# A change to a kernel

A Trainium2 kernel in Tile. Each change is traced through the code before it is run; then its result is given, and at the end why.

## The inputs

From the reference program:

~~~python
D_MODEL = 2048
BATCH = 1
SEQ = 256
DEPTH = 1
D_MIX = D_MODEL
D_FOX = D_MIX // 2
D_HGRN = D_MIX - D_FOX
FOX_HEADS = 8
FOX_HEAD_DIM = D_FOX // FOX_HEADS
HGRN_EXPAND = 128
HGRN_HEADS = D_HGRN // HGRN_EXPAND
HGRN_DV = D_HGRN // HGRN_HEADS
D_FF = 5632
CONV_WIDTH = 3
PLE_DIM = 256
Q_BLOCK = 128
CHUNK = 64
EPS = 1e-6
OFF_FOX_K = D_FOX
OFF_FOX_V = 2 * D_FOX
OFF_FOX_F = 3 * D_FOX
OFF_HG_Q = OFF_FOX_F + FOX_HEADS
OFF_HG_F = OFF_HG_Q + D_HGRN
OFF_HG_I = OFF_HG_F + D_HGRN
OFF_HG_G = OFF_HG_I + D_HGRN
N_IN = OFF_HG_G + D_HGRN
kernel_name = 'fox_hgrn2_parallel_hybrid_block'
_drawn_inputs = setup_inputs
def setup_inputs(seed: int = 0) -> dict:
    key = jax.random.key(seed)
    ks = jax.random.split(key, 20)
    f32 = jnp.float32
    def nrm(k, shape, fan_in):
        return jax.random.normal(k, shape, f32) * fan_in ** -0.5
    def gain(k, shape):
        return 1.0 + 0.01 * jax.random.normal(k, shape, f32)
    return {
        'x': jax.random.normal(ks[0], (BATCH, SEQ, D_MODEL), f32),
        'p': jax.random.normal(ks[1], (DEPTH, BATCH, SEQ, PLE_DIM), f32),
        'g_mix_pre': gain(ks[2], (DEPTH, D_MODEL)),
        'w_in': nrm(ks[3], (DEPTH, D_MODEL, N_IN), D_MODEL),
        'b_fox_f': jax.random.uniform(ks[4], (DEPTH, FOX_HEADS), f32, minval=1.0, maxval=4.0),
        'w_hgrn_lb': 0.1 * jax.random.normal(ks[5], (DEPTH, D_HGRN), f32),
        'g_hgrn_out': gain(ks[6], (DEPTH, HGRN_DV)),
        'w_out': nrm(ks[7], (DEPTH, D_MIX, D_MODEL), D_MIX),
        'g_mix_post': gain(ks[8], (DEPTH, D_MODEL)),
        'g_ffn_pre': gain(ks[9], (DEPTH, D_MODEL)),
        'w_up': nrm(ks[10], (DEPTH, D_MODEL, 2 * D_FF), D_MODEL),
        'conv_w': nrm(ks[11], (DEPTH, CONV_WIDTH, 2 * D_FF), CONV_WIDTH),
        'conv_b': 0.01 * jax.random.normal(ks[12], (DEPTH, 2 * D_FF), f32),
        'w_down': nrm(ks[13], (DEPTH, D_FF, D_MODEL), D_FF),
        'g_ffn_post': gain(ks[14], (DEPTH, D_MODEL)),
        'g_ple_in': gain(ks[15], (DEPTH, D_MODEL)),
        'w_ple_gate': nrm(ks[16], (DEPTH, D_MODEL, D_MODEL), D_MODEL),
        'w_ple_proj': nrm(ks[17], (DEPTH, PLE_DIM, D_MODEL), PLE_DIM),
        'g_ple_post': gain(ks[18], (DEPTH, D_MODEL)),
    }
def setup_inputs(seed=0):
    import zlib
    import numpy as np
    out = dict(_drawn_inputs(seed))
    spreads = {}
    factors = {'g_mix_pre': 3.495,
     'g_hgrn_out': 34.377,
     'g_mix_post': 35.768,
     'g_ffn_pre': 40.4,
     'conv_b': 41.867,
     'g_ffn_post': 184.293,
     'g_ple_in': 175.018,
     'g_ple_post': 200.0}
    for name, (base, spread) in spreads.items():
        noise = np.random.default_rng([zlib.crc32(name.encode()), seed]).standard_normal(out[name].shape)
        drawn = base * np.exp(spread * noise) if base else spread * noise
        out[name] = __import__('jax').numpy.asarray(drawn.astype(out[name].dtype))
    for name, factor in factors.items():
        out[name] = (out[name] * factor).astype(out[name].dtype)
    return out
~~~

## The kernel

This version passes the check below.

~~~python
import numpy as np
from contextlib import ExitStack
import concourse.bass as bass
import concourse.tile as tile
from concourse import mybir
from concourse._compat import with_exitstack
F32 = mybir.dt.float32
F32R = mybir.dt.float32r
I8 = mybir.dt.int8
AF = mybir.ActivationFunctionType
ALU = mybir.AluOpType
AX = mybir.AxisListType
P = 128
S = 256
D = 2048
KT = D // P
NH = 8
FF = 5632
NF = FF // P
PLE = 256
EPS = 1e-6
OFF_K = 1024
OFF_V = 2048
OFF_HQ = 3080
OFF_HF = 4104
OFF_HI = 5128
WPIECE = 1032
LEVELS = (1, 2, 4, 8, 16, 32, 64)
@with_exitstack
def block_kernel(ctx, tc, a, out):
    nc = tc.nc
    x_d = a["x"]
    w_in = a["w_in"][0]
    const = ctx.enter_context(tc.tile_pool(name="const", bufs=1))
    wp = ctx.enter_context(tc.tile_pool(name="wp", bufs=1))
    big = ctx.enter_context(tc.tile_pool(name="big", bufs=1))
    acc_p = ctx.enter_context(tc.tile_pool(name="acc", bufs=4, space=bass.MemoryType.PSUM))
    aux_p = ctx.enter_context(tc.tile_pool(name="aux", bufs=4, space=bass.MemoryType.PSUM))
    vT = const.tile([P, 57], F32, name="vT")
    nc.scalar.dma_start(vT, a["vec"])
    nc.scalar.preload_act_table_set("natural_log_exp_and_others")
    cnt = [0]
    def nm(s):
        cnt[0] += 1
        return f"{s}_{cnt[0]}"
    def acc():
        return acc_p.tile([P, 512], F32, tag="acc", name=nm("acc"))
    def aux():
        return aux_p.tile([P, 512], F32, tag="aux", name=nm("aux"))
    def f32(t):
        return t.bitcast(F32)
    def piece(src, parts=1, pool=None, bufs=3, before=None, into=None):
        k, w = src.shape[1:]
        n = k * w
        raw = wp.tile([P, WPIECE], F32, tag="raw", name=nm("raw"), bufs=4)
        pool = pool or wp
        hi, lo = into or (pool.tile([P, WPIECE], F32R, tag=h, name=nm(h), bufs=bufs) for h in ("hi", "lo"))
        for i in range(parts):
            r = slice(i * n // parts, (i + 1) * n // parts)
            ks = slice(i * k // parts, (i + 1) * k // parts)
            if before:
                before(i)
            nc.sync.dma_start(raw[:, r].rearrange("p (k c) -> p k c", c=w), src[:, ks, :])
            nc.scalar.copy(hi[:, r], raw[:, r])
            nc.vector.tensor_sub(lo[:, r], raw[:, r], f32(hi[:, r]))
        return tuple(t[:, :n].rearrange("p (k c) -> p k c", c=w) for t in (hi, lo))
    def load_late(dst, src):
        tc.keep_in_program_order(nc.sync.dma_start(dst, src))
    def mm3(ps, l, r, first, last):
        nc.tensor.matmul(ps, l[0], r[0], start=first, stop=False)
        nc.tensor.matmul(ps, l[0], r[1], start=False, stop=False)
        nc.tensor.matmul(ps, l[1], r[0], start=False, stop=last)
    def joined(dst, ps, pool, scale=None, bufs=1):
        t = pool.tile([P, S], F32, tag="half", name=nm("half"), bufs=bufs)
        nc.scalar.activation(t, ps[:, S:], AF.Copy, scale=1.0 if scale is None else scale)
        if scale is None:
            nc.vector.tensor_add(dst, ps[:, :S], t)
        else:
            nc.vector.scalar_tensor_tensor(dst, ps[:, :S], scale, t, ALU.mult, ALU.add)
    def k_tiles(w, k0, n, cols):
        return w[k0 * P : (k0 + n) * P, cols].rearrange("(k p) c -> p k c", p=P)
    def feat_tiles(w, col, act_t, pump=None, parts=1, first=None, alloc=None, nt=2):
        ps = [(alloc or acc)() for _ in range(nt)]
        g = 8 // nt
        for kk in range(KT // g):
            before = (lambda i: first(kk, i)) if first else None
            hi, lo = piece(k_tiles(w, kk * g, g, slice(col, col + nt * P)), parts, before=before)
            for k in range(g):
                kt = kk * g + k
                for n in range(nt):
                    f = slice(n * P, (n + 1) * P)
                    both = (ps[n], hi[:, k, f], act_t[2][:, kt, :])
                    cross = (ps[n][:, :S], lo[:, k, f], act_t[0][:, kt, :])
                    for o, l, r in (both, cross) if kt == 0 else (cross, both):
                        wide = r.shape[-1] > S
                        nc.tensor.matmul(o, l, r, start=kt == 0 and wide, stop=kt == KT - 1 and wide)
            if pump:
                pump()
        return ps
    def tok_chunk(w, col, act_t, kts, pump=None, lag=0, width=512, **kw):
        ps = [acc()[:, :width] for _ in range(2)]
        g = 1024 // width
        n = len(kts) // g
        pieces = []
        def part(i, t):
            tt = slice(t * P, (t + 1) * P)
            hi, lo = pieces[i]
            for k in range(g):
                kt = kts[g * i] + k
                mm3(
                    ps[t],
                    (act_t[0][:, kt, tt], act_t[1][:, kt, tt]),
                    (hi[:, k, :], lo[:, k, :]),
                    i == 0 and k == 0,
                    i == n - 1 and k == g - 1,
                )
        for i in range(n + lag):
            if i < n:
                pieces.append(piece(k_tiles(w, kts[g * i], g, slice(col, col + width)), **kw))
                part(i, 0)
            if i >= lag:
                part(i - lag, 1)
            if pump:
                pump()
        return ps
    ident = const.tile([P, P], F32, name="ident")
    nc.gpsimd.memset(ident, 0.0)
    nc.gpsimd.affine_select(
        out=ident, in_=ident, compare_op=ALU.not_equal, fill=1.0, base=0, pattern=[[-1, P]], channel_multiplier=1
    )
    ones = const.tile([P, 256], F32, name="ones")
    nc.gpsimd.memset(ones, 1.0)
    warm = aux()
    for _ in range(4):
        nc.tensor.matmul(warm[:, :S], ones[:, :P], ones, start=True, stop=True)
    mhalf = const.tile([P, 4], F32, name="mhalf")
    nc.gpsimd.memset(mhalf, -0.5)
    def rstd_of(dst, ss, n, width):
        nc.gpsimd.tensor_scalar(dst, ss, 1.0 / width, EPS, ALU.mult, ALU.add)
        nc.gpsimd.tensor_tensor(dst, dst, mhalf[:, :n], ALU.pow)
    def rstd_rows(dst, rstd):
        dg = const.tile([P, S], F32, tag="diag", name=nm("diag"))
        for t in range(2):
            nc.vector.tensor_scalar(dg[:, t * P : (t + 1) * P], ident, rstd[:, t : t + 1], None, ALU.mult)
        ps = aux()
        nc.tensor.matmul(ps[:, :S], ones[:, :P], dg, start=True, stop=True)
        nc.scalar.copy(dst, ps[:, :S])
    junk = const.tile([P, 512], F32, name="junk")
    g_mix, g_ffn, g_ple = (vT[:, i * KT : (i + 1) * KT] for i in range(3))
    g_o = vT[:, 56:57]
    def split_tile(name):
        parts = [big.tile([P, n, 2 * S], F32R, tag=tag, name=f"{name}_{tag}") for n, tag in ((12, "A"), (4, "B"))]
        class View:
            def __init__(self, c0, c1):
                self.cols = slice(c0, c1)
            def __getitem__(self, at):
                p, kt, c = at
                return parts[kt // 12][p, kt % 12, self.cols][:, c]
        return View(0, S), View(S, 2 * S), View(0, 2 * S)
    xT = split_tile("xT")
    rbc = const.tile([P, S], F32, tag="rbc", name="rbc_x")
    rst = const.tile([P, 2], F32, tag="rst", name="rst_x")
    def split_from(ps, g, hi, lo):
        nc.scalar.activation(hi, ps, AF.Copy, scale=g)
        nc.vector.scalar_tensor_tensor(lo, ps, g, f32(hi), ALU.mult, ALU.subtract)
    def rows_to_t(rows, k0, g, dst):
        for kt in (k0, k0 + 1):
            ps = aux()
            for t in range(2):
                nc.tensor.transpose(ps[:, t * P : (t + 1) * P], rows[:, t, kt * P : (kt + 1) * P], ident)
            split_from(ps[:, :S], g[:, kt : kt + 1], dst[0][:, kt, :], dst[1][:, kt, :])
    def sum_sq(dst, src):
        return nc.scalar.activation(junk[:, : src.free_size()], src, AF.Square, accum_out=dst)
    yp = ctx.enter_context(ExitStack())
    yT_pool = yp.enter_context(tc.tile_pool(name="yT", bufs=1))
    yT = tuple(yT_pool.tile([P, KT, S], F32R, name=n) for n in ("yT_hi", "yT_lo"))
    p1 = ctx.enter_context(ExitStack())
    pp = p1.enter_context(tc.tile_pool(name="p1", bufs=1))
    def scr(shape=None, name="s"):
        n = 512 if shape is None else int(np.prod(shape))
        t = pp.tile([P, 512], F32, tag="scr", name=nm(name), bufs=6)[:, :n]
        if shape is not None and len(shape) == 2:
            t = t.rearrange("p (a b) -> p a b", a=shape[0])
        return t
    def load_xt(ci, i):
        kt = ci * 2 + i
        x_ = scr((S,), name="xt")
        nc.sync.dma_start(x_, a["xT"][kt * P : (kt + 1) * P, :])
        split_from(x_, g_mix[:, kt : kt + 1], xT[0][:, kt, :], xT[1][:, kt, :])
    ssx = const.tile([P, 2, 4], F32, name="ssx")
    xrow = [pp.tile([P, 2, 1024], F32, tag=t, name=f"x_{t}") for t in ("v_h", "v_f")]
    def load_x(ci, i):
        t, c = divmod(ci, 4)
        x_ = xrow[t].rearrange("p a b -> p (a b)")[:, c * 512 : (c + 1) * 512]
        nc.sync.dma_start(x_, x_d[t * P : (t + 1) * P, c * 512 : (c + 1) * 512])
        sum_sq(ssx[:, t, c : c + 1], x_)
    def stats_x():
        sst = const.tile([P, 2], F32, tag="sst", name="sst_x")
        nc.vector.tensor_reduce(sst, ssx, axis=AX.X, op=ALU.add)
        rstd_of(rst, sst, 2, D)
        rstd_rows(rbc, rst)
    rst_x = rst
    masks = pp.tile([P, 1024], I8, name="masks")
    dmask = masks[:, 768:]
    keep = pp.tile([P, 512], F32, name="keep")
    nc.gpsimd.memset(keep, 1.0)
    nc.gpsimd.memset(keep.rearrange("p (n c) -> p n c", c=64)[:, :, 0:1], 0.0)
    tri = pp.tile([P, P], F32, name="tri")
    nc.gpsimd.affine_select(
        out=tri, in_=ones[:, :P], compare_op=ALU.is_ge, fill=0.0, base=0, pattern=[[1, P]], channel_multiplier=-1
    )
    lb = pp.tile([P, NH], F32, name="lb")
    oml = pp.tile([P, NH], F32, name="oml")
    wl = vT[:, 48:56]
    lbt = pp.tile([P, 3, NH], F32, name="lbt")
    nc.vector.tensor_sub(lbt[:, 0, :], wl, wl)
    nc.scalar.activation(lbt[:, 0, :], lbt[:, 0, :], AF.Exp)
    nc.vector.reciprocal(lbt[:, 1, :], lbt[:, 0, :])
    nc.vector.tensor_mul(lbt[:, 2, :], lbt[:, 0, :], lbt[:, 1, :])
    nc.vector.tensor_sub(lb, lbt[:, 2, :], lbt[:, 2, :])
    nc.vector.tensor_scalar(oml, lb, -1.0, 1.0, ALU.mult, ALU.add)
    sc = [pp.tile([P, 4, P], F32, name=f"sc{i}") for i in range(4)]
    for i in range(4):
        nc.gpsimd.memset(sc[i], 0.0)
    chk = [pp.tile([P, 4, 64], F32, name=f"chk{i}") for i in range(2)]
    for i in range(2):
        nc.gpsimd.memset(chk[i], 0.0)
    off = [pp.tile([P, 2, P], F32, name=f"off{i}") for i in range(4)]
    cb = pp.tile([P, NH, 3, P], F32, name="cb")
    c_tok = pp.tile([P, 2, NH], F32, name="c_tok")
    bfb = pp.tile([P, NH], F32, name="bfb")
    def pair_tile(tag, name, bufs):
        return pp.tile([P, 2, S], F32, tag=tag, name=nm(name), bufs=bufs)
    side = []
    quota = [0.0, 1.2]
    def pump():
        quota[0] += quota[1]
        n = int(quota[0])
        quota[0] -= n
        while n and side:
            try:
                next(side[0])
                n -= 1
            except StopIteration:
                side.pop(0)
    def log_sigmoid(dst, f, n):
        na = scr((n,), "na")
        nc.vector.scalar_tensor_tensor(na, f, -1.0, f, ALU.mult, ALU.min)
        nc.scalar.activation(na, na, AF.Exp)
        ln = scr((n,), "ln")
        nc.scalar.activation(ln, na, AF.Ln, bias=ones[:, 0:1])
        nc.vector.scalar_tensor_tensor(dst, f, 0.0, ln, ALU.min, ALU.subtract)
        return ln
    def hgrn_scores(pr, F, Q):
        fl = lambda t: t.rearrange("p h t -> p (h t)")
        Ff = fl(F)
        ls = scr(name="ls")
        L = log_sigmoid(ls, Ff, 512)
        xm = scr(name="xm")
        nc.vector.tensor_scalar(xm, Ff, -43.0, None, ALU.max)
        nc.scalar.activation(xm, xm, AF.Exp, scale=-1.0)
        yield
        for h in range(2):
            hs = slice(h * S, (h + 1) * S)
            nc.scalar.activation(
                xm[:, hs], xm[:, hs], AF.Ln, bias=ones[:, 0:1], scale=lb[:, 2 * pr + h : 2 * pr + h + 1]
            )
        nc.vector.tensor_add(ls, ls, xm)
        K = pair_tile("K", "K", 3)
        kx = scr(name="kx")
        nc.vector.scalar_tensor_tensor(kx, Ff, 0.0, L, ALU.max, ALU.add)
        nc.scalar.activation(fl(K), kx, AF.Exp, scale=-1.0)
        yield
        for h in range(2):
            nc.vector.tensor_scalar(K[:, h, :], K[:, h, :], oml[:, 2 * pr + h : 2 * pr + h + 1], None, ALU.mult)
        cum = pair_tile("cum", "cum", 3)
        nc.vector.tensor_tensor_scan(fl(cum), keep, ls, 0.0, ALU.mult, ALU.add)
        yield
        scf = sc[pr]
        ch = chk[pr % 2]
        chunks = [(2 * h + b, h, b * P, o) for h in range(2) for b in range(2) for o in (0, 64)]
        ps = aux()
        for i, h, b, o in chunks:
            ts = slice(b + o, b + o + 64)
            nc.tensor.matmul(ps[o : o + 64, i * 64 : (i + 1) * 64], K[:, h, ts], Q[:, h, ts], start=True, stop=True)
        nc.vector.copy_predicated(ch.rearrange("p a t -> p (a t)"), dmask, ps[:, :256])
        yield
        half = lambda t, B: fl(t).rearrange("p (n w b) -> p n w b", w=2, b=B)
        D64 = None
        for li, B in enumerate(LEVELS):
            nn = 512 // (2 * B)
            c4 = half(cum, B)
            Dt = scr(name="D")
            D4 = Dt.rearrange("p (n w b) -> p n w b", w=2, b=B)
            W = pair_tile("W", "W", 2)
            W4 = half(W, B)
            QK = pair_tile("QK", "QK", 2)
            QK4 = half(QK, B)
            if B < 64:
                r = c4[:, :, 0, B - 1 : B].to_broadcast([P, nn, 2 * B])
                nc.vector.tensor_sub(
                    Dt.rearrange("p (n c) -> p n c", c=2 * B), fl(cum).rearrange("p (n c) -> p n c", c=2 * B), r
                )
                nc.scalar.activation(W4[:, :, 1, :], D4[:, :, 1, :], AF.Exp)
            else:
                r = c4[:, :, 0, B - 1 : B].to_broadcast([P, nn, B])
                nc.vector.tensor_sub(D4[:, :, 0, :], c4[:, :, 0, :], r)
                nc.scalar.activation(W4[:, :, 1, :], c4[:, :, 1, :], AF.Exp)
                D64 = Dt
            nc.scalar.activation(W4[:, :, 0, :], D4[:, :, 0, :], AF.Exp, scale=-1.0)
            nc.vector.tensor_mul(QK4[:, :, 1, :], W4[:, :, 1, :], half(Q, B)[:, :, 1, :])
            nc.vector.tensor_mul(QK4[:, :, 0, :], W4[:, :, 0, :], half(K, B)[:, :, 0, :])
            yield
            ps = aux()
            if B < 64:
                for i, h, b, o in chunks:
                    blk = QK[:, h, b + o : b + o + 64]
                    nc.tensor.matmul(
                        ps[o : o + 64, i * 32 : (i + 1) * 32],
                        blk,
                        blk.rearrange("p (n w b) -> p n w b", w=2, b=B)[:, :, 1, :],
                        start=True,
                        stop=True,
                    )
                nc.vector.copy_predicated(
                    ch.rearrange("p a t -> p (a t)").rearrange("p (n w b) -> p n w b", w=2, b=B)[:, :, 1, :],
                    masks[:, li * P : (li + 1) * P].rearrange("p (n b) -> p n b", b=B),
                    ps[:, :P].rearrange("p (n b) -> p n b", b=B),
                )
            else:
                for o in (0, 64):
                    nc.gpsimd.tensor_copy(scf[o : o + 64, :, o : o + 64], ch[o : o + 64, :, :])
                for i in range(4):
                    blk = QK[:, i // 2, (i % 2) * P : (i % 2 + 1) * P]
                    nc.tensor.matmul(ps[:64, i * 64 : (i + 1) * 64], blk[:, :64], blk[:, 64:], start=True, stop=True)
                nc.scalar.copy(scf[:64, :, 64:], ps[:64, :256].rearrange("p (i t) -> p i t", i=4))
            yield
        c4 = cum.rearrange("p h (c t) -> p h c t", t=64)
        D4 = D64.rearrange("p (h c t) -> p h c t", h=2, t=64)
        Dt = scr(name="D128")
        E4 = Dt.rearrange("p (h c t) -> p h c t", h=2, t=64)
        l1 = c4[:, :, 1, 63:64].to_broadcast([P, 2, 64])
        l2 = c4[:, :, 2, 63:64].to_broadcast([P, 2, 64])
        nc.vector.tensor_sub(E4[:, :, 0, :], D4[:, :, 0, :], l1)
        nc.vector.tensor_sub(E4[:, :, 1, :], c4[:, :, 1, :], l1)
        nc.vector.tensor_add(E4[:, :, 3, :], c4[:, :, 3, :], l2)
        W = pair_tile("W", "W", 2)
        W4 = W.rearrange("p h (c t) -> p h c t", t=64)
        QK = pair_tile("QK", "QK", 2)
        E3 = Dt.rearrange("p (h t) -> p h t", h=2)
        nc.scalar.activation(W[:, :, :P], E3[:, :, :P], AF.Exp, scale=-1.0)
        nc.scalar.activation(W4[:, :, 2, :], c4[:, :, 2, :], AF.Exp)
        nc.scalar.activation(W4[:, :, 3, :], E4[:, :, 3, :], AF.Exp)
        nc.vector.tensor_mul(QK[:, :, :P], W[:, :, :P], K[:, :, :P])
        nc.vector.tensor_mul(QK[:, :, P:], W[:, :, P:], Q[:, :, P:])
        yield
        ps = aux()
        for h in range(2):
            nc.tensor.matmul(ps[:, h * P : (h + 1) * P], QK[:, h, :P], QK[:, h, P:], start=True, stop=True)
        nc.scalar.copy(off[pr].rearrange("p h t -> p (h t)"), ps[:, :256])
        yield
    def hgrn_out(pr, sg):
        ps = aux()
        for h in range(2):
            fs = slice((2 * pr + h) * P, (2 * pr + h + 1) * P)
            o0 = ps[:, 2 * h * P : (2 * h + 1) * P]
            o1 = ps[:, (2 * h + 1) * P : (2 * h + 2) * P]
            nc.tensor.matmul(o0, sc[pr][:, 2 * h, :], v_h[:, 0, fs], start=True, stop=True)
            nc.tensor.matmul(o1, off[pr][:, h, :], v_h[:, 0, fs], start=True, stop=False)
            nc.tensor.matmul(o1, sc[pr][:, 2 * h + 1, :], v_h[:, 1, fs], start=False, stop=True)
        so = pp.tile([P, 4], F32, tag="so", name=nm("so"), bufs=2)
        for i in range(4):
            sum_sq(so[:, i : i + 1], ps[:, i * P : (i + 1) * P])
        ro = pp.tile([P, 4], F32, tag="ro", name=nm("ro"), bufs=2)
        rstd_of(ro, so, 4, P)
        yield
        y = scr((4, P), "y")
        for h in range(2):
            fs = slice((2 * pr + h) * P, (2 * pr + h + 1) * P)
            for b in range(2):
                i = 2 * h + b
                nc.vector.scalar_tensor_tensor(
                    y[:, i, :], ps[:, i * P : (i + 1) * P], ro[:, i : i + 1], sg[:, b, fs], ALU.mult, ALU.mult
                )
        yield
        pt = aux()
        for i in range(4):
            nc.tensor.transpose(pt[:, i * P : (i + 1) * P], y[:, i, :], ident)
        k0 = NH + 2 * pr
        split_from(
            pt.rearrange("p (k t) -> p k t", k=2), g_o, yT[0][:, k0 : k0 + 2, :], yT[1][:, k0 : k0 + 2, :]
        )
        yield
    def fox_gates(fa):
        f2 = fa.rearrange("p t h -> p (t h)")
        ls = scr((2, NH), "lsf")
        log_sigmoid(ls.rearrange("p t h -> p (t h)"), f2, 2 * NH)
        ps = aux()
        nc.tensor.matmul(ps[:, :NH], tri, ls[:, 0, :], start=True, stop=True)
        nc.tensor.matmul(ps[:, NH : 2 * NH], ones[:, :P], ls[:, 0, :], start=True, stop=False)
        nc.tensor.matmul(ps[:, NH : 2 * NH], tri, ls[:, 1, :], start=False, stop=True)
        nc.vector.tensor_copy(c_tok.rearrange("p t h -> p (t h)"), ps[:, : 2 * NH])
        yield
        pt = aux()
        for t in range(2):
            nc.tensor.transpose(pt[:NH, t * P : (t + 1) * P], c_tok[:, t, :], ident)
        cT = scr((S,), "cT")
        nc.vector.tensor_copy(cT[:NH, :], pt[:NH, :S])
        flat = pp.tile([1, NH, S], F32, tag="sg", name="cflat")
        nc.scalar.dma_start(flat, cT[:NH, :])
        for h in range(NH):
            nc.gpsimd.partition_broadcast(cb[:, h, 1:3, :].rearrange("p a t -> p (a t)"), flat[:, h, :])
        for s_, d_ in ((1, 0), (2, 2)):
            nc.gpsimd.affine_select(
                out=cb[:, :, d_, :], in_=cb[:, :, s_, :], compare_op=ALU.is_ge, fill=1e30, base=0,
                pattern=[[0, NH], [-1, P]], channel_multiplier=1,
            )
        yield
    def fox_head(h, QT, KTt):
        ps = aux()
        nc.tensor.matmul(ps[:, :P], QT[:, :P], KTt[:, :P], start=True, stop=True)
        nc.tensor.matmul(ps[:, P : 3 * P], QT[:, P:], KTt, start=True, stop=True)
        L = scr((3 * P,), "L")
        cbh = cb[:, h, :, :].rearrange("p a t -> p (a t)")
        rng = (slice(0, P), slice(P, 3 * P))
        nmx = pp.tile([P, 2], F32, tag="nmx", name=nm("nmx"), bufs=4)
        for t in range(2):
            nc.vector.scalar_tensor_tensor(
                L[:, rng[t]], ps[:, rng[t]], c_tok[:, t, h : h + 1], cbh[:, rng[t]], ALU.add, ALU.subtract
            )
        yield
        rs = pp.tile([P, 2], F32, tag="rs", name=nm("rs"), bufs=4)
        for t in range(2):
            nc.vector.tensor_reduce(nmx[:, t : t + 1], L[:, rng[t]], axis=AX.X, op=ALU.max, negate=True)
            nc.scalar.activation(L[:, rng[t]], L[:, rng[t]], AF.Exp, bias=nmx[:, t : t + 1], accum_out=rs[:, t : t + 1])
        nc.vector.reciprocal(rs, rs)
        for t in range(2):
            nc.vector.tensor_scalar(L[:, rng[t]], L[:, rng[t]], rs[:, t : t + 1], None, ALU.mult)
        yield
        pt = aux()
        for i in range(3):
            nc.tensor.transpose(pt[:, i * P : (i + 1) * P], L[:, i * P : (i + 1) * P], ident)
        PT = scr((3 * P,), "PT")
        nc.scalar.copy(PT, pt[:, : 3 * P])
        po = aux()
        fs = slice(h * P, (h + 1) * P)
        nc.tensor.matmul(po[:, :P], v_f[:, 0, fs], PT[:, :P], start=True, stop=True)
        nc.tensor.matmul(po[:, P:S], v_f[:, 0, fs], PT[:, P : 2 * P], start=True, stop=False)
        nc.tensor.matmul(po[:, P:S], v_f[:, 1, fs], PT[:, 2 * P :], start=False, stop=True)
        nc.scalar.copy(yT[0][:, h, :], po[:, :S])
        nc.vector.tensor_sub(yT[1][:, h, :], po[:, :S], f32(yT[0][:, h, :]))
        yield
    def by_rows(dst):
        for n in range(2):
            nc.gpsimd.tensor_mul(dst[:, n, :], dst[:, n, :], rbc)
    def drain_feat(dst, ps, scale=None, rows=True):
        for n in range(2):
            joined(dst[:, n, :], ps[n], pp, scale)
        if rows:
            by_rows(dst)
    fps = feat_tiles(w_in, OFF_HF, xT, None, 2, load_xt, aux, nt=4)
    Fs = [pair_tile("F", "F", 2) for _ in range(2)]
    for i in range(2):
        drain_feat(Fs[i], fps[2 * i : 2 * i + 2], rows=False)
    qps = feat_tiles(w_in, OFF_HQ, xT, None, 1, load_x, nt=4)
    stats_x()
    for i in range(2):
        half, mt = slice(i * 512, (i + 1) * 512), scr(name="mt")
        nc.scalar.dma_start(mt, a["masks"][:, half])
        nc.gpsimd.tensor_copy(masks[:, half], mt)
    nc.scalar.dma_start(bfb, a["b_fox_f"].broadcast_to([P, NH]))
    for i in range(2):
        by_rows(Fs[i])
        Q = pair_tile("Q", "Q", 3)
        drain_feat(Q, qps[2 * i : 2 * i + 2])
        side.append(hgrn_scores(i, Fs[i], Q))
    for pr in range(2, 4):
        F = pair_tile("F", "F", 2)
        drain_feat(F, feat_tiles(w_in, OFF_HF + pr * 256, xT, pump))
        Q = pair_tile("Q", "Q", 3)
        drain_feat(Q, feat_tiles(w_in, OFF_HQ + pr * 256, xT, pump))
        side.append(hgrn_scores(pr, F, Q))
    v_h = pp.tile([P, 2, 1024], F32, tag="v_h", name="v_h")
    for c in range(2):
        ps = tok_chunk(w_in, OFF_HI + c * 512, xT, list(range(KT)), pump)
        for t in range(2):
            nc.scalar.activation(v_h[:, t, c * 512 : (c + 1) * 512], ps[t], AF.Copy, scale=rst_x[:, t : t + 1])
    fps = [[acc() for _ in range(2)] for _ in range(2)] + [[aux() for _ in range(2)]]
    for kt in range(KT):
        hi, lo = (t[:, 0, :] for t in piece(k_tiles(w_in, kt, 1, slice(OFF_V, OFF_V + 1032))))
        for c in range(3):
            cs = slice(c * 344, (c + 1) * 344)
            for t in range(2):
                tt = slice(t * P, (t + 1) * P)
                mm3(
                    fps[c][t][:, :344], (xT[0][:, kt, tt], xT[1][:, kt, tt]), (hi[:, cs], lo[:, cs]),
                    kt == 0, kt == KT - 1,
                )
        pump()
    v_f = pp.tile([P, 2, 1024], F32, tag="v_f", name="v_f")
    fa = pp.tile([P, 2, NH], F32, name="fa")
    for c in range(3):
        w = 344 if c < 2 else 336
        for t in range(2):
            nc.scalar.activation(
                v_f[:, t, c * 344 : c * 344 + w], fps[c][t][:, :w], AF.Copy, scale=rst_x[:, t : t + 1]
            )
            if c == 2:
                nc.vector.scalar_tensor_tensor(
                    fa[:, t, :], fps[c][t][:, 336:344], rst_x[:, t : t + 1], bfb, ALU.mult, ALU.add
                )
    side.append(fox_gates(fa))
    sg = pp.tile([P, 2, 1024], F32, tag="sg", name="sg")
    for c in range(2):
        ps = tok_chunk(w_in, OFF_HI + 1024 + c * 512, xT, list(range(KT)), pump)
        for t in range(2):
            nc.scalar.activation(sg[:, t, c * 512 : (c + 1) * 512], ps[t], AF.Silu, scale=rst_x[:, t : t + 1])
    for pr in range(4):
        side.append(hgrn_out(pr, sg))
    for pr in range(4):
        QT = pair_tile("Q", "QT", 3)
        drain_feat(QT, feat_tiles(w_in, pr * 256, xT, pump), float(P) ** -0.5)
        KTt = pair_tile("K", "KT", 3)
        drain_feat(KTt, feat_tiles(w_in, OFF_K + pr * 256, xT, pump))
        for h in range(2):
            side.append(fox_head(2 * pr + h, QT[:, h, :], KTt[:, h, :]))
    while side:
        pump()
    p1.close()
    hp = ctx.enter_context(tc.tile_pool(name="hp", bufs=1, side="right"))
    hres = hp.tile([P, 2, D], F32, name="hres")
    pT = tuple(hp.tile([P, 2, S], F32R, name=n) for n in ("pT_hi", "pT_lo"))
    e01 = hp.tile([P, 2, 1024], F32, name="e01")
    p2 = ctx.enter_context(ExitStack())
    p2p = p2.enter_context(tc.tile_pool(name="p2", bufs=1))
    pin = p2p.tile([P, 2, S], F32, name="pin")
    def split_p():
        tc.keep_in_program_order(nc.scalar.copy(pT[0], pin))
        tc.keep_in_program_order(nc.vector.tensor_sub(pT[1], pin, f32(pT[0])))
    def e_piece(c, **kw):
        return piece(k_tiles(a["w_ple_proj"][0], 0, 2, slice(c * 512, (c + 1) * 512)), **kw)
    def e_chunk(w):
        ps = [acc(), acc()]
        for t in range(2):
            tt = slice(t * P, (t + 1) * P)
            for k in range(2):
                mm3(ps[t], (pT[0][:, k, tt], pT[1][:, k, tt]), (w[0][:, k, :], w[1][:, k, :]), k == 0, k == 1)
        return ps
    def chunked_post(w, act_t, kts, gname, gb, mg, ss, c_e, e_kw, load):
        eps, ew = [], []
        for c in range(4):
            cs = slice(c * 512, (c + 1) * 512)
            if c == 3:
                ew = [e_piece(c_e + i, **e_kw[i]) for i in range(2)]
            ps = tok_chunk(w, c * 512, act_t, kts)
            if c == 0:
                load_late(gb, a[gname].broadcast_to([P, D]))
            if c in load:
                load[c]()
            if c == 3:
                eps.append(e_chunk(ew[0]))
            for t in range(2):
                sum_sq(ss[:, t, c : c + 1], ps[t])
                nc.vector.tensor_mul(mg[:, t, cs], ps[t], gb[:, cs])
        eps.append(e_chunk(ew[1]))
        return eps
    pin_order = tc.keep_in_program_order
    def e_drain(ps, c, dst):
        for t in range(2):
            pin_order(nc.scalar.copy(dst[:, t, c * 512 : (c + 1) * 512], ps[t]))
    def residual(mg, ss, g, dst, name, eps, e_dst, r_out):
        e_drain(eps[0], 0, e_dst)
        st = const.tile([P, 2], F32, tag="sst", name=nm("sst"))
        nc.vector.tensor_reduce(st, ss, axis=AX.X, op=ALU.add)
        r = const.tile([P, 2], F32, tag="rst2", name=nm("rst2"))
        rstd_of(r, st, 2, D)
        ss2 = const.tile([P, 2, 4], F32, tag="ss2", name=nm("ss2"))
        def add(c):
            cs = slice(c * 512, (c + 1) * 512)
            for t in range(2):
                pin_order(
                    nc.vector.scalar_tensor_tensor(
                        hres[:, t, cs], mg[:, t, cs], r[:, t : t + 1], hres[:, t, cs], ALU.mult, ALU.add
                    )
                )
        def squares(i):
            c, t = divmod(i, 2)
            pin_order(sum_sq(ss2[:, t, c : c + 1], hres[:, t, c * 512 : (c + 1) * 512]))
        add(0)
        add(1)
        rows_to_t(hres, 0, g, dst)
        e_drain(eps[1], 1, e_dst)
        rows_to_t(hres, 2, g, dst)
        add(2)
        add(3)
        for k0 in range(4, KT, 2):
            yield
            rows_to_t(hres, k0, g, dst)
            if k0 > 4:
                squares(k0 // 2 - 3)
        yield
        squares(5)
        squares(6)
        squares(7)
        st = const.tile([P, 2], F32, tag="sst", name=nm("sst"))
        nc.vector.tensor_reduce(st, ss2, axis=AX.X, op=ALU.add)
        rstd_of(r_out, st, 2, D)
    mg = p2p.tile([P, 2, D], F32, name="mg")
    gb = p2p.tile([P, D], F32, name="gb1")
    ss = const.tile([P, 2, 4], F32, tag="ss", name="ss_mix")
    kts = list(range(NH, KT)) + list(range(NH))
    load = {
        0: lambda: load_late(pin, k_tiles(a["pT"], 0, 2, slice(0, S))),
        1: lambda: load_late(hres[:, 0, :], x_d[:P, :]),
        2: lambda: (load_late(hres[:, 1, :], x_d[P:, :]), split_p()),
    }
    eps = chunked_post(a["w_out"][0], yT, kts, "g_mix_post", gb, mg, ss, 0, [dict(pool=p2p, bufs=2)] * 2, load)
    hT = split_tile("h1T")
    rst = const.tile([P, 2], F32, tag="rst", name="rst_h1")
    h1_steps = residual(mg, ss, g_ffn, hT, "h1", eps, e01, rst)
    next(h1_steps)
    p2.close()
    yp.close()
    p3 = ctx.enter_context(ExitStack())
    p3p = p3.enter_context(tc.tile_pool(name="p3", bufs=1))
    cv = p3p.tile([P, 4, 88], F32, name="cv")
    nc.scalar.dma_start(cv, a["conv"])
    act = tuple(p3p.tile([P, NF, S], F32R, name=n) for n in ("act_hi", "act_lo"))
    p3x = ctx.enter_context(ExitStack())
    p3s = p3x.enter_context(tc.tile_pool(name="p3s", bufs=1))
    def conv(ps, j):
        u = p3s.tile([P, S], F32, tag="u", name=nm("u"), bufs=2)
        joined(u, ps, p3s, bufs=2)
        nc.gpsimd.tensor_mul(u, u, rbc1)
        c = p3s.tile([P, S], F32, tag="c", name=nm("c"), bufs=3)
        nc.scalar.activation(c, u, AF.Identity, scale=cv[:, 2, j : j + 1], bias=cv[:, 3, j : j + 1])
        nc.vector.scalar_tensor_tensor(c[:, 1:], u[:, : S - 1], cv[:, 1, j : j + 1], c[:, 1:], ALU.mult, ALU.add)
        nc.vector.scalar_tensor_tensor(c[:, 2:], u[:, : S - 2], cv[:, 0, j : j + 1], c[:, 2:], ALU.mult, ALU.add)
        return c
    w_up = a["w_up"][0]
    def gate_tile(ps, j, s_):
        nc.scalar.activation(s_, conv(ps, j), AF.Silu)
    def up_tile(ps, j, s_):
        c = conv(ps, NF + j)
        nc.vector.tensor_mul(c, c, s_)
        nc.scalar.copy(act[0][:, j, :], c)
        nc.vector.tensor_sub(act[1][:, j, :], c, f32(act[0][:, j, :]))
    rbc1 = const.tile([P, S], F32, tag="rbc", name="rbc_h1")
    def h1_step(last):
        next(h1_steps, None)
        if last:
            rstd_rows(rbc1, rst)
    todo = [(h1_step, (i == 6,)) for i in range(7)]
    def pump3():
        if todo:
            f, args = todo.pop(0)
            f(*args)
    for gr in range(NF // 4):
        js = range(4 * gr, 4 * gr + 4)
        gates = [p3s.tile([P, S], F32, tag="sgate", name=nm("sgate"), bufs=5) for _ in js]
        for f, col, alloc in ((gate_tile, 0, acc), (up_tile, FF, aux)):
            ps = feat_tiles(w_up, col + gr * 512, hT, pump3, alloc=alloc, nt=4)
            todo += [(f, (ps[n], j, gates[n])) for n, j in enumerate(js)]
    while todo:
        pump3()
    p3x.close()
    p4x = ctx.enter_context(ExitStack())
    p4p = p4x.enter_context(tc.tile_pool(name="p4", bufs=1))
    fgb = big.tile([P, 3, D], F32, tag="A", name="fgb")
    fg, gb2 = fgb[:, :2, :], fgb[:, 2, :]
    eb = big.tile([P, 2, 1024], F32R, tag="B", name="eb")
    e_kw = [dict(pool=p4p, bufs=1), dict(into=(eb[:, 0, :], eb[:, 1, :]))]
    ss = const.tile([P, 2, 4], F32, tag="ss", name="ss_ff")
    eps = chunked_post(a["w_down"][0], act, list(range(NF)), "g_ffn_post", gb2, fg, ss, 2, e_kw, {})
    p4x.close()
    p3.close()
    p5 = ctx.enter_context(tc.tile_pool(name="p5", bufs=1))
    h2T = tuple(p5.tile([P, KT, S], F32R, name=n) for n in ("h2T_hi", "h2T_lo"))
    e23 = p5.tile([P, 2, 1024], F32, name="e23")
    rst3 = const.tile([P, 2], F32, tag="rst", name="rst_h2")
    h2_steps = residual(fg, ss, g_ple, h2T, "h2", eps, e23, rst3)
    next(h2_steps)
    gb3 = p5.tile([P, D], F32, name="gb3")
    ss = const.tile([P, 2, 5], F32, name="ss_ple")
    cols = ((0, 512), (512, 512), (1024, 512), (1536, 256), (1792, 256))
    e_at = lambda t, c, w: (e01 if c < 1024 else e23)[:, t, c % 1024 : c % 1024 + w]
    for i, (c, w) in enumerate(cols):
        kw = dict(lag=4, pool=p5, bufs=5) if i == 4 else {}
        ps = tok_chunk(a["w_ple_gate"][0], c, h2T, list(range(KT)), lambda: next(h2_steps, None), width=w, **kw)
        if i == 0:
            load_late(gb3, a["g_ple_post"].broadcast_to([P, D]))
        for t in range(2):
            e = e_at(t, c, w)
            gt = p5.tile([P, 512], F32, tag="gt", name=nm("gt"), bufs=2)[:, :w]
            nc.scalar.activation(gt, ps[t], AF.Sigmoid, scale=rst3[:, t : t + 1])
            nc.vector.tensor_mul(gt, e, gt)
            sum_sq(ss[:, t, i : i + 1], gt)
            nc.vector.tensor_mul(e, gt, gb3[:, c : c + w])
    for t in range(2):
        st = const.tile([P, 1], F32, tag="st5", name=nm("st5"), bufs=2)
        nc.vector.tensor_reduce(st, ss[:, t, :], axis=AX.X, op=ALU.add)
        r = const.tile([P, 1], F32, tag="rst5", name=nm("rst5"), bufs=2)
        rstd_of(r, st, 1, D)
        for c in range(0, D, 512):
            cs = slice(c, c + 512)
            e = e_at(t, c, 512)
            nc.vector.scalar_tensor_tensor(e, e, r, hres[:, t, cs], ALU.mult, ALU.add)
            nc.sync.dma_start(out[t * P : (t + 1) * P, cs], e)
_WEIGHTS = ("w_in", "w_out", "w_up", "w_down", "w_ple_gate", "w_ple_proj")
_ROWS = ("b_fox_f", "g_mix_post", "g_ffn_post", "g_ple_post")
def chunk_masks():
    s_ = np.arange(P)[:, None] % 64
    t_ = np.arange(64)[None, :]
    cols = []
    for B in LEVELS[:6]:
        m = (s_ // (2 * B) == t_ // (2 * B)) & (s_ % (2 * B) < B)
        cols.append(np.tile(m[:, t_[0] % (2 * B) >= B], (1, 4)))
    cols.append(np.tile(s_ == t_, (1, 4)))
    return np.concatenate(cols, axis=1).astype(np.float32)
def layouts(inputs):
    f = {n: np.asarray(inputs[n]) for n in inputs}
    cols = lambda v: v.reshape(-1, P).T
    arrays = {n: f[n] for n in _WEIGHTS + _ROWS}
    arrays["x"] = f["x"][0]
    arrays["xT"] = f["x"][0].T
    arrays["pT"] = f["p"][0, 0].T
    arrays["vec"] = np.concatenate(
        [cols(f[n][0]) for n in ("g_mix_pre", "g_ffn_pre", "g_ple_in", "w_hgrn_lb", "g_hgrn_out")], axis=1
    )
    taps = [f["conv_w"][0, 0], f["conv_w"][0, 1], f["conv_w"][0, 2], f["conv_b"][0]]
    arrays["conv"] = np.stack([cols(v) for v in taps], axis=1)
    arrays["masks"] = chunk_masks()
    return {n: np.ascontiguousarray(v) for n, v in arrays.items()}
def build(arrays):
    import concourse.bacc as _bacc
    nc = _bacc.Bacc("TRN2", target_bir_lowering=False, num_devices=1)
    aps = {n: nc.dram_tensor(f"in_{n}_dram", v.shape, F32, kind="ExternalInput").ap() for n, v in arrays.items()}
    out = nc.dram_tensor("out_0_dram", (1, S, D), F32, kind="ExternalOutput").ap()
    with tile.TileContext(nc) as tc:
        block_kernel(tc, aps, out[0])
    return nc
def kernel(**inputs):
    from concourse.bass_utils import run_bass_kernel_spmd as _run
    arrays = layouts(inputs)
    nc = build(arrays)
    r = _run(nc, [{f"in_{n}_dram": v for n, v in arrays.items()}], core_ids=[0])
    return r.results[0]["out_0_dram"]
~~~

## The check

Each version is built for the chip and then run in the instruction-level simulator with its race detector on. The run must end, and the outputs must be finite and agree with the reference within bounds. A version can fail by a data race, a semaphore race, a deadlock, NaN or inf, wrong values, a read of memory that it has not written, or a refusal by the build. The simulator fills memory that was never written with NaN and refuses most reads of bytes that still belong to an earlier tile. Tile gives a tile its slot at its first write; tiles of one tag take their slots in the order in which the code first writes them, while other ready work may be reordered; a deadlock over slots is found when the kernel is built.

## Change 1, to the kernel above

~~~diff
--- before.py
+++ after.py
@@ -138,10 +138,12 @@
     def rstd_of(dst, ss, n, width):
         nc.gpsimd.tensor_scalar(dst, ss, 1.0 / width, EPS, ALU.mult, ALU.add)
         nc.gpsimd.tensor_tensor(dst, dst, mhalf[:, :n], ALU.pow)
-    def rstd_rows(dst, rstd):
+    def rstd_diag(rstd):
         dg = const.tile([P, S], F32, tag="diag", name=nm("diag"))
         for t in range(2):
             nc.vector.tensor_scalar(dg[:, t * P : (t + 1) * P], ident, rstd[:, t : t + 1], None, ALU.mult)
+        return dg
+    def rstd_bcast(dst, dg):
         ps = aux()
         nc.tensor.matmul(ps[:, :S], ones[:, :P], dg, start=True, stop=True)
         nc.scalar.copy(dst, ps[:, :S])
@@ -198,7 +200,7 @@
         sst = const.tile([P, 2], F32, tag="sst", name="sst_x")
         nc.vector.tensor_reduce(sst, ssx, axis=AX.X, op=ALU.add)
         rstd_of(rst, sst, 2, D)
-        rstd_rows(rbc, rst)
+        rstd_bcast(rbc, rstd_diag(rst))
     rst_x = rst
     masks = pp.tile([P, 1024], I8, name="masks")
     dmask = masks[:, 768:]
@@ -226,13 +228,14 @@
     for i in range(2):
         nc.gpsimd.memset(chk[i], 0.0)
     off = [pp.tile([P, 2, P], F32, name=f"off{i}") for i in range(4)]
-    cb = pp.tile([P, NH, 3, P], F32, name="cb")
+    lev = pp.tile([P, 6, 2, S], F32, tag="cb", name="lev")
     c_tok = pp.tile([P, 2, NH], F32, name="c_tok")
     bfb = pp.tile([P, NH], F32, name="bfb")
     def pair_tile(tag, name, bufs):
         return pp.tile([P, 2, S], F32, tag=tag, name=nm(name), bufs=bufs)
     side = []
-    quota = [0.0, 1.2]
+    cbs = []
+    quota = [0.0, 1.0]
     def pump():
         quota[0] += quota[1]
         n = int(quota[0])
@@ -279,62 +282,80 @@
         scf = sc[pr]
         ch = chk[pr % 2]
         chunks = [(2 * h + b, h, b * P, o) for h in range(2) for b in range(2) for o in (0, 64)]
-        ps = aux()
-        for i, h, b, o in chunks:
-            ts = slice(b + o, b + o + 64)
-            nc.tensor.matmul(ps[o : o + 64, i * 64 : (i + 1) * 64], K[:, h, ts], Q[:, h, ts], start=True, stop=True)
-        nc.vector.copy_predicated(ch.rearrange("p a t -> p (a t)"), dmask, ps[:, :256])
-        yield
         half = lambda t, B: fl(t).rearrange("p (n w b) -> p n w b", w=2, b=B)
-        D64 = None
-        for li, B in enumerate(LEVELS):
+        def operands(li):
+            B = LEVELS[li]
             nn = 512 // (2 * B)
             c4 = half(cum, B)
             Dt = scr(name="D")
             D4 = Dt.rearrange("p (n w b) -> p n w b", w=2, b=B)
             W = pair_tile("W", "W", 2)
             W4 = half(W, B)
-            QK = pair_tile("QK", "QK", 2)
-            QK4 = half(QK, B)
             if B < 64:
+                QK = lev[:, li, :, :]
                 r = c4[:, :, 0, B - 1 : B].to_broadcast([P, nn, 2 * B])
                 nc.vector.tensor_sub(
                     Dt.rearrange("p (n c) -> p n c", c=2 * B), fl(cum).rearrange("p (n c) -> p n c", c=2 * B), r
                 )
                 nc.scalar.activation(W4[:, :, 1, :], D4[:, :, 1, :], AF.Exp)
             else:
+                QK = pair_tile("QK", "QK", 2)
                 r = c4[:, :, 0, B - 1 : B].to_broadcast([P, nn, B])
                 nc.vector.tensor_sub(D4[:, :, 0, :], c4[:, :, 0, :], r)
                 nc.scalar.activation(W4[:, :, 1, :], c4[:, :, 1, :], AF.Exp)
-                D64 = Dt
             nc.scalar.activation(W4[:, :, 0, :], D4[:, :, 0, :], AF.Exp, scale=-1.0)
+            QK4 = half(QK, B)
             nc.vector.tensor_mul(QK4[:, :, 1, :], W4[:, :, 1, :], half(Q, B)[:, :, 1, :])
             nc.vector.tensor_mul(QK4[:, :, 0, :], W4[:, :, 0, :], half(K, B)[:, :, 0, :])
-            yield
+            return QK, Dt
+        def products(lis):
             ps = aux()
-            if B < 64:
+            for n, li in enumerate(lis):
+                QK, B = lev[:, li, :, :], LEVELS[li]
                 for i, h, b, o in chunks:
                     blk = QK[:, h, b + o : b + o + 64]
                     nc.tensor.matmul(
-                        ps[o : o + 64, i * 32 : (i + 1) * 32],
+                        ps[o : o + 64, n * P + i * 32 : n * P + (i + 1) * 32],
                         blk,
                         blk.rearrange("p (n w b) -> p n w b", w=2, b=B)[:, :, 1, :],
                         start=True,
                         stop=True,
                     )
+            return ps
+        def take(lis, ps):
+            for n, li in enumerate(lis):
+                B = LEVELS[li]
                 nc.vector.copy_predicated(
                     ch.rearrange("p a t -> p (a t)").rearrange("p (n w b) -> p n w b", w=2, b=B)[:, :, 1, :],
                     masks[:, li * P : (li + 1) * P].rearrange("p (n b) -> p n b", b=B),
-                    ps[:, :P].rearrange("p (n b) -> p n b", b=B),
+                    ps[:, n * P : (n + 1) * P].rearrange("p (n b) -> p n b", b=B),
                 )
-            else:
-                for o in (0, 64):
-                    nc.gpsimd.tensor_copy(scf[o : o + 64, :, o : o + 64], ch[o : o + 64, :, :])
-                for i in range(4):
-                    blk = QK[:, i // 2, (i % 2) * P : (i % 2 + 1) * P]
-                    nc.tensor.matmul(ps[:64, i * 64 : (i + 1) * 64], blk[:, :64], blk[:, 64:], start=True, stop=True)
-                nc.scalar.copy(scf[:64, :, 64:], ps[:64, :256].rearrange("p (i t) -> p i t", i=4))
+        for li in range(3):
+            operands(li)
             yield
+        dg = aux()
+        for i, h, b, o in chunks:
+            ts = slice(b + o, b + o + 64)
+            nc.tensor.matmul(dg[o : o + 64, i * 64 : (i + 1) * 64], K[:, h, ts], Q[:, h, ts], start=True, stop=True)
+        ps = products(range(3))
+        nc.vector.copy_predicated(ch.rearrange("p a t -> p (a t)"), dmask, dg[:, :256])
+        take(range(3), ps)
+        yield
+        for li in range(3, 6):
+            operands(li)
+            yield
+        QK, D64 = operands(6)
+        yield
+        ps = products(range(3, 6))
+        p64 = aux()
+        for i in range(4):
+            blk = QK[:, i // 2, (i % 2) * P : (i % 2 + 1) * P]
+            nc.tensor.matmul(p64[:64, i * 64 : (i + 1) * 64], blk[:, :64], blk[:, 64:], start=True, stop=True)
+        take(range(3, 6), ps)
+        for o in (0, 64):
+            nc.gpsimd.tensor_copy(scf[o : o + 64, :, o : o + 64], ch[o : o + 64, :, :])
+        nc.scalar.copy(scf[:64, :, 64:], p64[:64, :256].rearrange("p (i t) -> p i t", i=4))
+        yield
         c4 = cum.rearrange("p h (c t) -> p h c t", t=64)
         D4 = D64.rearrange("p (h c t) -> p h c t", h=2, t=64)
         Dt = scr(name="D128")
@@ -392,6 +413,8 @@
         )
         yield
     def fox_gates(fa):
+        cb = pp.tile([P, NH, 3, P], F32, tag="cb", name="cb")
+        cbs.append(cb)
         f2 = fa.rearrange("p t h -> p (t h)")
         ls = scr((2, NH), "lsf")
         log_sigmoid(ls.rearrange("p t h -> p (t h)"), f2, 2 * NH)
@@ -421,7 +444,7 @@
         nc.tensor.matmul(ps[:, :P], QT[:, :P], KTt[:, :P], start=True, stop=True)
         nc.tensor.matmul(ps[:, P : 3 * P], QT[:, P:], KTt, start=True, stop=True)
         L = scr((3 * P,), "L")
-        cbh = cb[:, h, :, :].rearrange("p a t -> p (a t)")
+        cbh = cbs[0][:, h, :, :].rearrange("p a t -> p (a t)")
         rng = (slice(0, P), slice(P, 3 * P))
         nmx = pp.tile([P, 2], F32, tag="nmx", name=nm("nmx"), bufs=4)
         for t in range(2):
@@ -601,6 +624,7 @@
         yield
         squares(5)
         squares(6)
+        yield
         squares(7)
         st = const.tile([P, 2], F32, tag="sst", name=nm("sst"))
         nc.vector.tensor_reduce(st, ss2, axis=AX.X, op=ALU.add)
@@ -646,11 +670,10 @@
         nc.scalar.copy(act[0][:, j, :], c)
         nc.vector.tensor_sub(act[1][:, j, :], c, f32(act[0][:, j, :]))
     rbc1 = const.tile([P, S], F32, tag="rbc", name="rbc_h1")
-    def h1_step(last):
-        next(h1_steps, None)
-        if last:
-            rstd_rows(rbc1, rst)
-    todo = [(h1_step, (i == 6,)) for i in range(7)]
+    h1_diag = []
+    todo = [(next, (h1_steps, None))] * 8
+    todo.append((lambda: h1_diag.append(rstd_diag(rst)), ()))
+    todo.append((lambda: rstd_bcast(rbc1, h1_diag[0]), ()))
     def pump3():
         if todo:
             f, args = todo.pop(0)
~~~

### Trace

1. Hunks in order.
 - `rstd_rows` is split into `rstd_diag` (const tag `diag`, VectorE) and `rstd_bcast` (one `aux()` PSUM tile, a matmul, a ScalarE copy).
 - `stats_x` calls the two back to back.
 - `cb` becomes `lev`, `[P, 6, 2, S]`, tag `cb`. `cbs` is added, and the pump rate falls from 1.2 to 1.0.
 - `hgrn_scores` now has `operands`, `products` and `take`. Levels 0-5 go through `lev`, two aux tiles are live at once, and there are fewer yields.
 - `fox_gates` makes `cb` under tag `cb`; `fox_head` reads `cbs[0]`.
 - `residual` gains a `yield` before `squares(7)`.
 - The h1 `todo` becomes eight `next` items, one diag item and one broadcast item.

2. `lev` and `cb` space. `lev` is 6·2·256·4 = 12288 bytes per partition and `cb` is 8·3·128·4 = 12288. They share a tag with one slot, so the pool does not grow.
 Can `cb` be written while `lev` is needed? `side` is consumed from its head, so all four score generators end before `fox_gates` starts, and its `partition_broadcast` comes after the last `lev` reads in the code. The slot passes over once those matmuls finish. `cbs.append(cb)` runs in the first step of `fox_gates`, ahead of every `fox_head` in `side`. Closed.

3. Score operands. For li = 0, B = 1, `QK = lev[:, 0, :, :]` is `[P, 2, 256]`. Both halves are written by the two `tensor_mul`s, so no unwritten bytes are read. For li = 5, B = 32, it is the same with nn = 8. li = 6 uses the `QK` tag, and the returned `Dt` is `D64`, whose `w = 0` half is all that the D128 step reads (c index 0). The next generator's writes to `lev` after this one's matmuls are a tracked write-after-read.

4. Score PSUM. `products` writes columns `n * P + i * 32` up to 2·128 + 128 = 384, inside one 512-column bank. Rows o = 0 and 64 cover all partitions. Every matmul has `start=True` and nothing accumulates. The Trainium skill's PSUM page says that `first_mm` clears bits and not data, so earlier columns survive.
 `dg[:, :256]` and `p64[:64, :256]` are wholly written before being read. The diagonal and level masks select disjoint positions of `ch`, so moving the diagonal copy after three operand steps changes no value.

5. Aux slots during scores. `fps` holds two aux tiles through the V loop. A score step holds at most two more (`dg` and `ps`, or `ps` and `p64`), making four of `bufs=4`. Their drains need only `masks`, `ch`, `scf` and VectorE or ScalarE, so those two always come free. Closed.

6. Step counts. A score generator now yields 3 + 3 + 1 + 3 + 1 + 1 + 2 = 14 times, so four give 56. Pumps up to the append of `fox_gates` are 16 + 16 + 16 = 48; the first `sg` chunk adds 8, giving 56. `fox_gates` therefore runs its two steps during the second `sg` chunk.
 Does `cflat`, tag `sg` with one slot, block? It comes after `sg`'s first write and waits for `sg`'s release, which needs the second Silu and the `hgrn_out` reads. None of those uses `cflat` or `cb`, and `cT` holds only one of six `scr` slots, so ready work can go ahead of the waiting DMA. At the old rate, 64 pumps made 76 steps of 80, so `cflat` was also traced between the `sg` writes and the `hgrn_out` reads. No cycle.

7. `F`, `Q` and `K` rotation. F(3) is drained after 12 pumps and needs F(1)'s slot. F(1)'s readers are steps 15 and 16, traced later. Those steps need no acc tile and no F(3), so F(3)'s drain merely waits. QT3, at pump 28 of its loop, needs QT0, whose heads end at step 18. Closed.

8. `residual` by hand. The first `next` stops at the yield of k0 = 4. Calls 1 to 6 do k0 = 4 … 14, with squares 0 … 4 on calls 2 to 6. Call 7 does squares 5 and 6 and stops at the new yield. Call 8 does `squares(7)`, the reduction and `rstd_of`, then ends with `None`. Eight items match eight calls, so `rst` is written before the diag item. The lambda's `rst` is `rst_h1`, as nothing rebinds it. For h2, 8 calls occur in chunk 0 of the gate loop, before `rst3` is read: its sigmoid follows them. Closed.

9. Where the broadcast lands. `feat_tiles` with nt = 4 has g = 2 and KT // g = 8 pieces, so eight `pump3` calls. In group 0 the gate pass (`alloc=acc`) consumes exactly the eight `next` items. The diag and broadcast items remain, followed by the four appended `gate_tile` items.
 The up pass then runs with `alloc=aux`: `ps = [(alloc or acc)() for _ in range(nt)]`. In piece kk = 0, kt = 0 its matmuls write all four tiles before the first `pump()`. That fills all four aux slots.
 Pump 1 runs the diag item. Pump 2 runs `rstd_bcast`, whose `ps = aux()` is a fifth aux tile, first written after those four.

10. Can one of the four up tiles be freed before `rbc1` exists? Their only readers are in `up_tile`, through `joined(u, ps, p3s, bufs=2)`, which does not itself read `rbc1`. But `u` has tag `u`, `bufs=2`, and first writes follow code order: the gate tiles j = 0, 1, 2, 3 come at pumps 3 to 6, and the up tiles only afterwards.
 Gate 0 and gate 1 take both `u` slots. Each then meets `nc.gpsimd.tensor_mul(u, u, rbc1)`, which needs the copy `nc.scalar.copy(dst, ps[:, :S])` from the broadcast. Their `u` tiles stay live until that multiplication and the convolution have run.
 So gate 2's `u`, and hence the up tiles' `u`, cannot be written.

11. The cycle: the broadcast's matmul waits for an aux slot; the slot waits for `up_tile`'s `joined`; that waits for a `u` slot; that waits for gate 0's multiplication; that waits for `rbc1`; and `rbc1` waits for the broadcast. Can reordering break it? The order of first writes within a tag is fixed, so the broadcast cannot overtake the up tiles in `aux`, nor an up `u` overtake the gate ones.
 In the earlier form the seventh item, within the gate pass's eight pumps, also did the broadcast, so its aux tile came before any up tile. The extra yield and the separate diag item push it two pumps past that boundary.

12. Weighing. The score rewrite and the shared `cb` tag trace clean. The h1 broadcast is certain to stall on every schedule: five aux tiles for four slots, with the release depending on the fifth. A slot deadlock is found at build time, before any value is computed. The forecast is a deadlock.

Verdict before the run: it deadlocks (chance of passing: 4 in 100).

### Result

The version deadlocked.

~~~text
DeadlockException: Deadlock detected!
Tile u_847_4945 (needed by I-4948, InstTensorTensor from kernel.py::77) is waiting for a slot of tag 'u' of pool 'p3s' (bufs=2); all of that tag's slots are held by u_835_4881, u_841_4913.
Tile aux_831_4856 (needed by I-4857, InstMatmult from kernel.py::148) is waiting for a slot of tag 'aux' of pool 'aux' (bufs=4); all of that tag's slots are held by aux_820_4805, aux_821_4806, aux_822_4807, aux_823_4808.
Tile half_874_5062 (needed by I-5063, InstActivation from kernel.py::75) is waiting for a slot of tag 'half' of pool 'p3s' (bufs=2); all of that tag's slots are held by half_848_4946, half_854_4978.
Tile acc_868_5037 (needed by I-5049, InstMatmult from kernel.py::96) is waiting for a slot of tag 'acc' of pool 'acc' (bufs=4); all of that tag's slots are held by acc_781_4555, acc_782_4556, acc_866_5035, acc_867_5036.
Tile hi_889_5142 (needed by I-5145, InstTensorCopy from kernel.py::64) is waiting for a slot of tag 'hi' of pool 'wp' (bufs=3); all of that tag's slots are held by hi_871_5040, hi_877_5074, hi_883_5108.
Tile raw_903_5241 (needed by I-5244, InstDMACopy from kernel.py::63) is waiting for a slot of tag 'raw' of pool 'wp' (bufs=4); all of that tag's slots are held by raw_888_5141, raw_894_5175, raw_897_5197, raw_900_5219.
If the tiles on a line above must be live at the same time, raise bufs= for their tag or give some of them another tag.
  line 768, in kernel: nc = build(arrays)
  line 762, in build: with tile.TileContext(nc) as tc:
~~~

## Why change 1 failed

Another version passed the same check. Against the failing version:

~~~diff
--- before.py
+++ after.py
@@ -145,7 +145,7 @@
         return dg
     def rstd_bcast(dst, dg):
         ps = aux()
-        nc.tensor.matmul(ps[:, :S], ones[:, :P], dg, start=True, stop=True)
+        tc.keep_in_program_order(nc.tensor.matmul(ps[:, :S], ones[:, :P], dg, start=True, stop=True))
         nc.scalar.copy(dst, ps[:, :S])
     junk = const.tile([P, 512], F32, name="junk")
     g_mix, g_ffn, g_ple = (vT[:, i * KT : (i + 1) * KT] for i in range(3))
@@ -619,12 +619,9 @@
         for k0 in range(4, KT, 2):
             yield
             rows_to_t(hres, k0, g, dst)
-            if k0 > 4:
-                squares(k0 // 2 - 3)
-        yield
-        squares(5)
+            squares(k0 // 2 - 2)
+        yield
         squares(6)
-        yield
         squares(7)
         st = const.tile([P, 2], F32, tag="sst", name=nm("sst"))
         nc.vector.tensor_reduce(st, ss2, axis=AX.X, op=ALU.add)
@@ -671,9 +668,10 @@
         nc.vector.tensor_sub(act[1][:, j, :], c, f32(act[0][:, j, :]))
     rbc1 = const.tile([P, S], F32, tag="rbc", name="rbc_h1")
     h1_diag = []
-    todo = [(next, (h1_steps, None))] * 8
-    todo.append((lambda: h1_diag.append(rstd_diag(rst)), ()))
-    todo.append((lambda: rstd_bcast(rbc1, h1_diag[0]), ()))
+    def h1_end():
+        next(h1_steps, None)
+        h1_diag.append(rstd_diag(rst))
+    todo = [(next, (h1_steps,))] * 6 + [(h1_end, ()), (lambda: rstd_bcast(rbc1, h1_diag[0]), ())]
     def pump3():
         if todo:
             f, args = todo.pop(0)
~~~

The cycle lies in the h1 broadcast. `todo` starts with eight `next` items, then the diagonal, then `rstd_bcast`: ten items. `feat_tiles` with `nt=4` pumps 8 times per pass, so the group 0 gate pass uses up only the `next` items. The up pass (`alloc=aux`) then writes four `aux` tiles before its first pump, and the broadcast comes at its second.

The message names both slot waits; the links between them are read from the code. `aux_831_4856`, for the matmul of `rstd_bcast`, waits behind `aux_820_4805` to `aux_823_4808`, the four up tiles. These are freed only by `joined` in `up_tile`, whose `u` tiles come after the gates' in code order. `u_847_4945` waits behind `u_835_4881` and `u_841_4913`, which `nc.gpsimd.tensor_mul(u, u, rbc1)` keeps until the broadcast has written `rbc1`. The other waiting lines likely follow from this cycle.

The deciding rule is that tiles of one tag are first written in code order; the slot counts come from the code and the message.

The repair cures it. One yield fewer in `residual` and `h1_end`, which joins the last `next` to the diagonal, leave 6 + 1 + 1 = 8 items, so the broadcast runs at the gate pass's last pump, before any up tile. Whether `tc.keep_in_program_order` is also needed was not run. The original did the broadcast in its seventh item.

On a chip. The build stops while the instructions are being ordered, so no program exists and nothing reaches a chip.

The trace in hindsight. Steps 9 to 11 decided it: the fifth `aux` tile behind four up tiles, and the two `u` slots held by gates waiting for `rbc1`. The message names both waits, and both counts, `bufs=4` and `bufs=2`, agree.

Recounting gives 14 steps per score generator and 56 in all, 48 pumps before `fox_gates` is appended, 12288 bytes for `lev` and for `cb`, and eight calls that finish `h1_steps`.

Among the doubts, the passing version keeps the score rewrite, the shared `cb` tag and the 1.0 pump rate of steps 2 to 7, so those are settled for this check. The trace named no second fault.

To carry over. When work queued for a pump gains items, recount which pump reaches the item that produces a shared operand. If it slips past the first writes of a pass that fills every slot of the tag it needs, check whether freeing those slots depends on that operand.
